# A change to a kernel

A Trainium2 kernel in raw Bass. Each change is traced through the code before it is run; then its result is given, and at the end why.

## The inputs

From the reference program:

~~~python
D_MODEL = 2048
BATCH = 1
SEQ = 512
DEPTH = 1
DEC_BATCH = 8
DEC_SEQ = 4
PAST_LEN = 4096
PAGE_SIZE = 128
N_META = 16
H_A = 4
DH_A = 128
D_A = H_A * DH_A
H_IDX = 16
D_IDX = 64
TOPK_MAX = 256
N_BUCKETS = 32
MAX_DIST = 128
Q_BLOCK = 128
H_B = 12
P_B = 64
D_B = H_B * P_B
N_B = 128
G_B = 2
CONV_W = 4
CONV_B = D_B + 2 * G_B * N_B
H_C = 6
DK_C = 128
DV_C = 128
D_C = H_C * DV_C
CONV_C = 2 * H_C * DK_C + H_C * DV_C
D_MIX = D_A + D_B + D_C
D_FF = 4 * D_MODEL
CHUNK = 64
EPS = 1e-6
ATTN_SCALE = DH_A ** -0.5
IDX_SCALE = (H_IDX * D_IDX) ** -0.5
SPLIT_SIZES = (D_A, D_A, D_A, H_IDX * D_IDX, D_IDX, H_IDX, D_B, CONV_B, H_B, CONV_C, D_C, H_C, H_C)
N_IN = sum(SPLIT_SIZES)
kernel_name = "hybrid_dsa_ssd_gdn_decode_step"
~~~

The reference program's inputs, by name, type and shape:

~~~text
x_prompt: float32 [1, 512, 2048]
x_sample: float32 [8, 4, 2048]
cache_k: float32 [1, 320, 128, 4, 128]
cache_v: float32 [1, 320, 128, 4, 128]
cache_kidx: float32 [1, 320, 128, 64]
page_table: int32 [8, 32]
state_ssm_conv: float32 [1, 8, 3, 1280]
state_ssm: float32 [1, 8, 12, 64, 128]
state_gdn_conv: float32 [1, 8, 3, 2304]
state_gdn: float32 [1, 8, 6, 128, 128]
meta_tokens: float32 [16, 2048]
rel_bias: float32 [32, 4]
norm_mix: float32 [1, 2048]
w_in: float32 [1, 2048, 7784]
q_norm: float32 [1, 128]
k_norm: float32 [1, 128]
ssm_conv_w: float32 [1, 4, 1280]
ssm_conv_b: float32 [1, 1280]
ssm_dt_bias: float32 [1, 12]
ssm_A_log: float32 [1, 12]
ssm_D: float32 [1, 12]
ssm_norm: float32 [1, 768]
gdn_conv_w: float32 [1, 4, 2304]
gdn_dt_bias: float32 [1, 6]
gdn_A_log: float32 [1, 6]
gdn_norm: float32 [1, 128]
w_out: float32 [1, 2048, 2048]
norm_mlp: float32 [1, 2048]
w_up: float32 [1, 2048, 8192]
w_down: float32 [1, 8192, 2048]
~~~

## The kernel

This version passes the check below. Parts that the changes do not touch are left out, as marked.

~~~python
from collections import namedtuple
from contextlib import ExitStack
import numpy as np
import concourse.bass as bass
from concourse import mybir
F32 = mybir.dt.float32
U32 = mybir.dt.uint32
I32 = mybir.dt.int32
ALU = mybir.AluOpType
ACT = mybir.ActivationFunctionType
AX = mybir.AxisListType
AP = bass.AP
P = 128
D = 2048
KT = D // P
SEQ, META = 512, 16
TP = SEQ + META
DB, DT = 8, 4
TS = DB * DT
TOK = TP + TS
HALF = TOK // 2
NT = [128, 128, 128, 128, TOK - 512]
TAIL = NT[4]
TAILP = TP - 512
HA, DH = 4, 128
DA = HA * DH
HI, DI = 16, 64
# ... lines 28 to 83 left out
PARTS = 2
# ... lines 85 to 123 left out
class LoadAndNorm:
    def __init__(self, nc, dram, sb):
        self.nc, self.dram, self.sb = nc, dram, sb
    def enter(self, ctx, stage, ps):
        sem = lambda n: ctx.enter_context(self.nc.semaphore(f"ln_{n}"))
# ... lines 129 to 142 left out
    def lo_done(self, eng, k):
        if k % 2:
            eng.wait_ge(self.lo_odd, k // 2 + 1)
        else:
            eng.wait_ge(self.lo_even, k // 2 + 1)
# ... lines 148 to 237 left out
class ConvAhead:
    def __init__(self, nc, dram, sb, first_load):
        self.nc, self.dram, self.sb, self.at = nc, dram, sb, first_load + DIRECT[0]
    def enter(self, ctx, stored, staged):
        sem = lambda n: ctx.enter_context(self.nc.semaphore(f"ca_{n}"))
# ... lines 243 to 249 left out
        self.par_in, self.zeroed, self.laid, self.tapped, self.conv, self.silu, self.chain = (
            sem(n) for n in ("par_in", "zeroed", "laid", "tapped", "conv", "silu", "chain"))
# ... lines 252 to 290 left out
    def first_tap(self, act, job, evac, evicted):
# ... lines 292 to 295 left out
        if direct:
            rows = slice(R_CONV + P * DIRECT[m], R_CONV + P * (DIRECT[m] + 1))
            act.wait_ge(evac, evicted)
            act.dma_start(self.dram["projT"][rows, TP - 3:TOK], x[:, TP:RAW]).then_inc(self.tail_saved[m % 2], 16)
# ... lines 300 to 308 left out
    def taps(self, dve, job):
# ... lines 310 to 312 left out
        for i in range(1, 4):
            ins = dve.scalar_tensor_tensor(out=y, in0=x[:, i:i + YW], scalar=self.par[:, a, i:i + 1], in1=y,
                                           op0=ALU.mult, op1=ALU.add)
            if i < 3:
                ins.then_inc(self.chain, 1)
                dve.wait_ge(self.chain, 2 * j + i)
        ins.then_inc(self.conv, 1)
    def finish(self, act, job):
# ... lines 321 to 328 left out
        act.activation(x[:, 3 + TP:RAW].rearrange("p (b t) -> p b t", t=DT), src, ACT.Silu).then_inc(self.silu, 1)
# ... lines 330 to 337 left out
def project_in(nc, dram, sb, plan, tag, banks, side=None, front=None, ahead=None):
# ... lines 339 to 341 left out
    with ExitStack() as ctx:
        sem = lambda n: ctx.enter_context(nc.semaphore(f"{tag}_{n}"))
        stage = ctx.enter_context(nc.sbuf_tensor(f"{tag}_stage", [P, 4, CH], F32))
        ps = [ctx.enter_context(nc.psum_tensor(f"{tag}_ps{n}", [P, CH], F32)) for n in range(banks)]
        raw_in, hi_ready, split = ([sem(f"{n}{q}") for q in range(PARTS)] for n in ("raw_in", "hi_ready", "split"))
        product, stepped, evac = sem("product"), sem("stepped"), sem("evac")
# ... lines 348 to 377 left out
        def slot_free(eng, n):
            if n < 2:
                return
            if outputs(loads[n - 2]):
                eng.wait_ge(product, first_out[n - 1])
            else:
                eng.wait_ge(stepped, steps_until(n - 2))
        def low(eng, n):
            slot_free(eng, n)
            for q in range(PARTS):
                eng.wait_ge(raw_in[q], arrived(n))
                eng.wait_ge(hi_ready[q], n + 1)
                eng.tensor_tensor(f32r(ring[:, n % 2, 1, half_of(q, n)]), raw[:, q, whole(q, n)],
                                  ring[:, n % 2, 0, half_of(q, n)], ALU.subtract).then_inc(split[q], 1)
# ... lines 392 to 394 left out
        def _(sp):
            if front:
                front.sync(sp)
            for n, ld in enumerate(loads):
                half = ld.kn // PARTS
                for q in range(PARTS):
                    if n:
                        sp.wait_ge(split[q], n)
# ... lines 403 to 418 left out
        def _(pe):
            if front:
                front.tensor(pe)
            for n, ld in enumerate(loads):
# ... lines 423 to 425 left out
                def wait_for_split(k):
                    if k % half == 0:
                        pe.wait_ge(hi_ready[k // half], n + 1)
                        pe.wait_ge(split[k // half], n + 1)
                if ld.kind == "F":
                    for k in range(KT):
                        wait_for_split(k)
                        for a, x in ((0, 0), (0, 1), (1, 0)):
                            for y in range(2):
# ... lines 435 to 439 left out
                                if last:
                                    ins.then_inc(product, 1)
                        if side and k == KT // 2 - 1:
                            side.tensor(pe, 2 * n)
                else:
                    for m in range(5):
                        tok = slice(P * m, P * (m + 1)) if m < 4 else slice(TOK - P, TOK)
# ... lines 447 to 457 left out
                        if ld.step == 3:
                            ins.then_inc(product, 1)
# ... lines 460 to 464 left out
        def _(act):
# ... lines 466 to 482 left out
            for n, ld in enumerate(loads):
                for x in range(outputs(ld)):
                    b, at = first_out[n] + x, staged_until[n] + x
                    if strip(n) is not None:
                        act.wait_ge(product, b + 1)
# ... lines 488 to 496 left out
                    act.wait_ge(product, b + 1)
# ... lines 498 to 554 left out
class Chain:
    def __init__(self, eng, sem):
        self.eng, self.sem, self.n = eng, sem, 0
    def __call__(self, ins):
        self.n += 1
        ins.then_inc(self.sem, 1)
        self.eng.wait_ge(self.sem, self.n)
# ... lines 562 to 566 left out
def convolve(nc, dram, consts, sb):
    with ExitStack() as ctx:
        sem = lambda n: ctx.enter_context(nc.semaphore(n))
# ... lines 570 to 581 left out
        par_in, zeroed = sem("conv_par_in"), sem("conv_zeroed")
# ... lines 583 to 585 left out
        small_out, l3_turned, l3_out, saved, chain = (
# ... lines 587 to 590 left out
        before = lambda at: sum(f in nth for f in strips[0:at])
# ... lines 592 to 608 left out
        g_par_in, cleared, raw_in, g_chain, exp_u, ln_w, exp_b, rate_ready, g_ready, sums, cums, done = (
            sem(f"g_{n}") for n in ("par_in", "cleared", "raw_in", "chain", "exp_u", "ln_w", "exp_b", "rate_ready",
# ... lines 611 to 615 left out
        def _(sp):
# ... lines 617 to 629 left out
            for k, f in enumerate(own_at):
# ... lines 631 to 634 left out
                if k == 0:
                    sp.dma_start(state[:, :, :, :], dram["conv_state"]).then_inc(par_in, 16)
                    sp.dma_start(par[:, :, :], dram["conv_par"]).then_inc(par_in, 16)
# ... lines 638 to 652 left out
        def _(pool):
            pool.memset(raw[:, :, :], 0.0).then_inc(cleared, 1)
            pool.memset(xp[:, :, 0:3], 0.0).then_inc(zeroed, 1)
            pool.wait_ge(par_in, 32)
# ... lines 657 to 669 left out
        def _(act):
# ... lines 671 to 709 left out
            act.wait_ge(par_in, 32)
# ... lines 711 to 726 left out
        def _(dve):
# ... lines 728 to 783 left out
            dve.wait_ge(par_in, 32)
# ... lines 785 to 854 left out
def scans(nc, dram, consts, sb):
    with ExitStack() as ctx:
        sem = lambda n: ctx.enter_context(nc.semaphore(f"sc_{n}"))
# ... lines 858 to 897 left out
        def _(pe):
# ... lines 899 to 906 left out
            def states():
                for x, (kind, i) in enumerate(ITEMS):
                    tok = slice(P * i, P * (i + 1))
# ... lines 910 to 1262 left out
def scans_tail(nc, dram, sb):
    with ExitStack() as ctx:
        sem = lambda n: ctx.enter_context(nc.semaphore(f"tl_{n}"))
# ... lines 1266 to 1272 left out
        n, m, tok = TAIL, P, slice(512, TOK)
# ... lines 1274 to 1301 left out
        def _(sp):
# ... lines 1303 to 1319 left out
            sp.dma_start(tail[:, 0:DBm], dram["projN"][tok, N_ZB:N_ZB + DBm]).then_inc(tg["z_tail"], 16)
            sp.dma_start(tail[:, DBm:2 * DBm], dram["projN"][tok, N_ZC:N_ZC + DC]).then_inc(tg["z_tail"], 16)
# ... lines 1322 to 1330 left out
        def _(pool):
# ... lines 1332 to 1350 left out
            for k in range(2):
                own = c_own[:, k, 1, TAILP:TAILP + DT]
                pool.tensor_copy(c_own[:, k, 0, 0:TAILP], bcT[:, 2 + k, 512:TP])
                pool.tensor_copy(AP(tensor=own.tensor, offset=own.offset, ap=[list(own.ap[0]), [TAIL + DT, DB], [1, DT]]),
                                 bcT[:, 2 + k, TP:TOK].rearrange("p (b t) -> p b t", b=DB)).then_inc(s["c_ready"], 1)
# ... lines 1356 to 1484 left out
        def _(act):
# ... lines 1486 to 1513 left out
            def gating():
                for pair in ((0, 1), (2, 3)):
# ... lines 1516 to 1528 left out
                    tiles = slice(pair[0], pair[1] + 1)
                    act.wait_ge(tg["ss_c"], pair[1] + 1)
                    act.activation(ss[:, tiles, 0:2], ss[:, tiles, 0:2], ACT.Sqrt, bias=sb["eps"][:, 0:1], scale=1.0 / 384
                                   ).then_inc(tg["root"], 1)
                    act.activation(ss[:, tiles, 2:8], ss[:, tiles, 2:8], ACT.Sqrt, bias=sb["eps"][:, 0:1], scale=1.0 / DK
# ... lines 1534 to 1537 left out
        def _(dve):
            s_step, d_step = Chain(dve, s["chain"]), Chain(dve, d["chain"])
# ... lines 1540 to 1636 left out
            def gating():
                step = Chain(dve, tg["chain"])
# ... lines 1639 to 1657 left out
def gate_and_norm(nc, dram, sb):
    with ExitStack() as ctx:
        sem = lambda n: ctx.enter_context(nc.semaphore(f"gn_{n}"))
        mix, ss, yb, yc = sb["mix"], sb["gate_ss"], sb["y_ssd"], sb["y_gdn"]
# ... lines 1662 to 1664 left out
        names = ("silu", "gated", "norm_c_done", "sq_b", "sq_c", "ss_c", "root", "normed", "turned", "out", "chain")
# ... lines 1666 to 1674 left out
        def _(act):
# ... lines 1676 to 1684 left out
            for i in range(5):
                m = NT[i]
                for g in range(3):
                    c = 3 * i + g
                    act.wait_ge(s["turned"], c + 1)
                    act.activation(mix[:, 4 * g:4 * g + 4, P * i:P * i + m], ps[c % 8][:, :, 0:m], ACT.Copy
# ... lines 1691 to 1703 left out
        def _(dve):
            step = Chain(dve, s["chain"])
# ... lines 1706 to 1731 left out
KB = 12
UNITS = D // P
TM = TOK - META
UW = KB * P
HM = (TOK - META) // 2
def kept_half(h):
    return slice(h * HM, (h + 1) * HM)
def in_time(*streams):
    due = [next(stream, None) for stream in streams]
    while any(at is not None for at in due):
        who = min((at, n) for n, at in enumerate(due) if at is not None)[1]
        due[who] = next(streams[who], None)
AS_FROM, AS_PER = (12.0, 24.0, 50.5, 89.0, 122.5, 156.0), (0.75, 1.65, 2.4, 2.1, 2.1, 3.0)
FIRST_UNIT, UNIT = 2.0, 10.6
def when(phase, r):
# ... lines 1747 to 1752 stand in the diff
    return logits_at(i, h) + (1.5 if i == 0 else 2.8 if i == 4 else 2 * AS_PER[i + 1])
def attend_and_project(nc, dram, consts, sb):
    with ExitStack() as ctx:
        sem = lambda n: ctx.enter_context(nc.semaphore(f"ao_{n}"))
        sbuf = lambda n, s: ctx.enter_context(nc.sbuf_tensor(f"ao_{n}", s, F32))
        psum = lambda n: ctx.enter_context(nc.psum_tensor(f"ao_{n}", [P, CH], F32))
        att, qz = sbuf("att", [P, 9, TOK]), sbuf("qz", [P, 8, 2, TP])
        qT, kT, kiT = att[:, 0:HA, :], att[:, HA:2 * HA, :], att[:, 2 * HA, :]
        v_tok, wi, toe, causal = sbuf("v_tok", [P, 5, DA]), sbuf("wi", [P, 5, HI]), sbuf("toe", [P, HA, 640]), sbuf("causal", [P, P])
        qi4, wq, sel, selw = sbuf("qi4", [P, P]), sbuf("wq", [P, 2]), sbuf("sel", [P, META]), sbuf("selw", [P, 2, META])
        mix = sb["mix"]
        reused, relu = mix[:, :, :].rearrange("p k t -> p (k t)"), sbuf("relu", [P, 2, TP])
        bm, lg = (reused[:, 2 * TP * x:2 * TP * (x + 1)].rearrange("p (x t) -> p x t", x=2) for x in range(2))
        outT = reused[:, 4 * TP:8 * TP].rearrange("p (h t) -> p h t", h=HA)
        xin = reused[:, 8 * TP:8 * TP + 4 * TM].rearrange("p (x t) -> p x t", x=4)
        sc, best = sbuf("sc", [P, 3, TP]), sbuf("best", [P, 2, 8])
        mx, den, pT = sbuf("mx", [P, 2]), sbuf("den", [P, 2]), sbuf("pT", [P, 2, 512])
        mh = sbuf("mh", [P, 2, KB, TM])
        ring, raw = sbuf("ring", [P, 2, 2, UW]), sbuf("raw", [P, PARTS, UW // PARTS])
# ... lines 1772 to 1783 stand in the diff
        rows, keys = [P, P, P, P, TAILP], [P * (i + 1) for i in range(4)] + [TP]
        blocks = lambda i: [(P * b, min(P, keys[i] - P * b)) for b in range(i + 1)]
        relus = lambda i, h: HI * (i - 1) + h
        half_of = lambda q: slice(UW // PARTS * q, UW // PARTS * (q + 1))
        WIDE = TP // 2
        wide = ((0, slice(0, WIDE)), (1, slice(WIDE, TP)))
# ... lines 1790 to 1801 left out
        def freed(eng, use):
# ... lines 1803 to 1805 left out
            if kind == "i":
                eng.wait_ge(s["relu_out"], relus(i, h) + 1)
            elif kind == "w":
                eng.wait_ge(s["relu_out"], relus(4, 0) + 2 * h + 2)
            elif kind == "s":
                eng.wait_ge(s["sums_out"], 1)
            else:
# ... lines 1813 to 1823 stand in the diff
        block = ctx.enter_context(nc.Block())
        @block.sync
        def _(sp):
            new = dram["projN"]
            flat = lambda name: (dram[name].rearrange("a b t h d -> (a b t) (h d)") if len(dram[name].shape) == 5
                                 else dram[name].rearrange("a b t d -> (a b t) d"))
            w_rows = dram["w_out"][0, DA:, :].rearrange("(q k p) n -> q p k n", q=PARTS, p=P)
            x_t = dram["xT"].rearrange("p (k t) -> p k t", k=KT)
            def weights():
                for n in range(UNITS):
                    yield unit_at(n - 2) + 4 if n > 1 else 0.0
                    for q in range(PARTS):
                        if n:
                            sp.wait_ge(split[q], n)
                        sp.dma_start(raw[:, q, :].rearrange("p (k w) -> p k w", k=KB // PARTS),
                                     w_rows[q][:, :, P * n:P * (n + 1)]).then_inc(raw_in[q], 16)
# ... lines 1840 to 1854 stand in the diff
                    tok = slice(P * i, P * i + NT[i])
                    sp.dma_start(wi[0:NT[i], i, :], new[tok, N_WI:N_WI + HI]).then_inc(s["wi_in"], 16)
                sp.dma_start(att[:, 0:2 * HA, :], att_t[:, 0:2 * HA, :]).then_inc(s["qk_in"], 16)
                skew = dram["skew"]
                for h in range(HA):
                    src = AP(tensor=skew.tensor, offset=skew[h].offset + 127, ap=[[767, P], [1, 640]])
                    sp.dma_start(toe[:, h, :], src).then_inc(s["toe_in"], 16)
                for i in range(5):
                    tok = slice(P * i, P * i + NT[i])
                    sp.dma_start(v_tok[0:NT[i], i, :], new[tok, N_V:N_V + DA]).then_inc(s["v_in"], 16)
                for hh in range(8):
                    sp.dma_start(wq[META * hh:META * (hh + 1), :], new[512:TP, N_WI + 2 * hh:N_WI + 2 * hh + 2]
                                 ).then_inc(s["wq_in"], 16)
            def inputs():
                yield 80.0
                for dst, tok, c, n in (("v_prompt", slice(0, TP), N_V, DA), ("v_sample", slice(TP, TOK), N_V, DA),
                                       ("kidx_prompt", slice(0, TP), N_KI, DI), ("kidx_sample", slice(TP, TOK), N_KI, DI)):
                    sp.dma_start(flat(dst), new[tok, c:c + n]).then_inc(s["copied"], 16)
            def x_tiles():
                for n in range(UNITS + 4):
                    if n >= 4:
                        yield unit_at(n - 3) + 5
                        sp.wait_ge(s["added"], 2 * (n - 3))
                        sp.dma_start(x_t[:, n - 4, META:], xin[:, n % 4, :]).then_inc(x_out[n % 4], 16)
                    if n < UNITS:
                        yield 13.0 + n if n < 4 else unit_at(n - 3) + 8
# ... lines 1881 to 1888 stand in the diff
            for h in range(HA):
                sp.dma_start(dram["mixT"][:, TOK * h:TOK * h + TP], outT[:, h, :]).then_inc(sb["mix_saved"], 16)
            sp.wait_ge(s["copied"], 64)
            for n in range(4):
                sp.wait_ge(x_out[n], 16 * UNITS // 4)
        @block.tensor
        def _(pe):
            def weights():
                for n in range(UNITS):
                    for k in range(KB):
                        yield unit_at(n) + UNIT / KB * k
                        if k % (KB // PARTS) == 0:
                            pe.wait_ge(hi_ready[k // (KB // PARTS)], n + 1)
# ... lines 1902 to 1908 stand in the diff
                                first, last = k == 0 and a == b == 0, k == KB - 1 and a == 1
                                if first and n >= 2:
                                    pe.wait_ge(s["added"], 2 * (n - 2) + half + 1)
                                ins = pe.matmul(w_ps[2 * (n % 2) + half][:, 0:HM], w, f32r(mh[:, b, k, kept_half(half)]),
                                                start=first, stop=last)
                                if last:
                                    ins.then_inc(s["product"], 1)
            def scores():
                for due, kind, i, h in order:
                    yield due
                    step = (kind, i, h)
                    n = rows[i]
                    q = slice(P * i, P * i + n)
                    for x in range(spans[step]):
# ... lines 1923 to 1934 stand in the diff
                    elif kind == "w":
                        pe.wait_ge(s["qi4_ready"], 2)
                        for ps, part in both(step):
                            last = pe.matmul(ps[:, 0:WIDE], qi4[half, :], kiT[half, part], start=True, stop=True)
                    elif kind == "s":
                        pe.wait_ge(s["w_scaled"], 2)
# ... lines 1941 to 1962 left out
            def values():
                for c in range(5 * HA):
# ... lines 1965 to 1968 left out
                    if c == 0:
                        pe.wait_ge(s["v_in"], 16 * 5)
# ... lines 1971 to 1973 left out
                        last = pe.matmul(o_ps[:, h, 0:n], v_tok[0:kn, b, DH * h:DH * (h + 1)],
                                         pT[0:kn, c % 2, n * b:n * (b + 1)], start=(b == 0), stop=(b == i))
                    last.then_inc(s["pv"], 1)
            in_time(scores(), turns_of_weights(), values(), weights())
        @block.scalar
# ... lines 1979 to 1996 stand in the diff
                                   ).then_inc(s["qi4_ready"], 1)
            def positive():
                for due, kind, i, h in order:
                    step = (kind, i, h)
                    if kind == "i":
# ... lines 2002 to 2027 left out
                        act.wait_ge(s["pv"], c - 1)
                    last = act.activation(pT[:, c % 2, 0:n * min(i + 1, 4)], t_ps[:, 0:n * min(i + 1, 4)], ACT.Copy)
                    if i == 4:
                        last = act.activation(pT[0:n, c % 2, 4 * n:5 * n], t_ps[0:n, 4 * n:5 * n], ACT.Copy)
                    last.then_inc(s["pT_out"], 1)
# ... lines 2033 to 2047 stand in the diff
                        pool.wait_ge(hi_ready[q], n + 1)
                        pool.tensor_tensor(f32r(ring[:, n % 2, 1, half_of(q)]), raw[:, q, :],
                                           ring[:, n % 2, 0, half_of(q)], ALU.subtract
                                           ).then_inc(split[q], 1)
            def biased():
                for c in range(5 * HA):
                    i, h = c // HA, c % HA
                    n, L = rows[i], keys[i]
                    yield logits_at(i, h) - 3.5
# ... lines 2057 to 2077 stand in the diff
            def sums():
                for n in range(UNITS):
                    yield unit_at(n + 1) + 3.0
                    dve.wait_ge(x_in[n % 4], 16 * (n // 4 + 1))
                    for half in range(2):
                        dst = xin[:, n % 4, kept_half(half)]
# ... lines 2084 to 2093 stand in the diff
                    mix_tile(k)
                dve.wait_ge(s["wi_in"], 16 * 5)
                dve.wait_ge(s["par_in"], 32)
                for i in range(5):
                    step(dve.tensor_scalar(wi[0:NT[i], i, :], wi[0:NT[i], i, :], float(HI * DI) ** -0.5, None, ALU.mult))
                yield when(1, 2)
                dve.wait_ge(s["wq_in"], 16 * 8)
                for p in range(2):
                    dve.tensor_scalar(selw[:, p, :], sel[:, :], wq[:, p:p + 1], float(HI * DI) ** -0.5, ALU.mult, ALU.mult
                                      ).then_inc(s["w_scaled"], 1)
# ... lines 2104 to 2142 left out
            def attend():
# ... lines 2144 to 2154 left out
                for i in range(1, 5):
                    n = rows[i]
                    x = sc[0:n, i % 3, 0:keys[i]]
                    for r in range(TOPP // 8):
# ... lines 2159 to 2163 left out
                        if i == 3 and r == 10:
# ... lines 2165 to 2170 left out
                            step(dve.tensor_tensor(sc[0:TAILP, 1, 512:TP], sc[0:TAILP, 1, 512:TP], causal[0:TAILP, 0:TAILP],
# ... lines 2172 to 2194 left out
            in_time(inputs(), attend(), sums())
# ... lines 2196 to 2211 left out
def rows_of(segment):
    return slice(TS * segment, TS * (segment + 1))
def sample_constants():
    r = np.arange(NROW)
    tok, h = r // HA, r % HA
    b, t = tok // DT, tok % DT
# ... lines 2218 to 2221 left out
    toks = np.concatenate([j[:, None] == tok[None, :], np.where(np.arange(DT)[None, :] > j[:, None] % DT, NEG, 0.0),
# ... lines 2223 to 2226 left out
def sample_scores(nc, dram, consts, sb):
    with ExitStack() as ctx:
        sem = lambda n: ctx.enter_context(nc.semaphore(f"ss_{n}"))
# ... lines 2230 to 2233 left out
        raw, laid = sbuf("raw", [P, GR, 2, 4 * DI]), sbuf("laid", [P, 2, 4, 2, DI])
        qs, qbd = sbuf("qs", [P, HI, TS]), sbuf("qbd", [P, 4, 2, HI, DT])
        kn, wi = sbuf("kn", [DT, DB, DI]), sbuf("wi", [TS, HI])
# ... lines 2237 to 2240 left out
        names = ("par_in", "q_in", "chain", "offs_ready", "laid", "q_ready", "w_turned", "w_ready", "turned", "kiT_ready",
# ... lines 2242 to 2248 left out
        def _(sp):
            for q in range(4):
                sp.dma_start(pt_i[32 * q:32 * (q + 1), :], dram["pages_q"][q].partition_broadcast(32)
                             ).then_inc(s["par_in"], 16)
            sp.dma_start(sb["c_rows"][:, :], consts["c_rows"]).then_inc(s["par_in"], 16)
            sp.dma_start(sb["c_toks"][:, :], consts["c_toks"]).then_inc(s["par_in"], 16)
            for x in range(2):
                src = dram["projT"][0:HI * DI, TP:TOK].rearrange("(h d) t -> d h t", d=DI)
                sp.dma_start(qs[64 * x:64 * (x + 1), :, :], src).then_inc(s["q_in"], 16)
            sp.dma_start(kn[:, :, :], dram["projN"][TP:TOK, N_KI:N_KI + DI].rearrange("(b s) d -> s b d", s=DT)
                         ).then_inc(s["q_in"], 16)
            sp.dma_start(wi[:, :], dram["projN"][TP:TOK, N_WI:N_WI + HI]).then_inc(s["q_in"], 16)
# ... lines 2261 to 2273 left out
        def _(dve):
            step = Chain(dve, s["chain"])
            dve.wait_ge(s["par_in"], 96)
# ... lines 2277 to 2282 left out
            for x in range(2):
                half = slice(64 * x, 64 * (x + 1))
# ... lines 2285 to 2287 left out
            step(dve.tensor_scalar(wi[:, :], wi[:, :], float(HI * DI) ** -0.5, None, ALU.mult))
# ... lines 2289 to 2387 left out
class Choose:
    def __init__(self, nc, dram, sb):
        self.nc, self.dram, self.sb = nc, dram, sb
    def enter(self, ctx, attend):
        names = ("in", "sq", "chain", "summed", "root", "normed", "turned", "out", "saved")
# ... lines 2393 to 2397 left out
    def vector(self, dve):
        s, sb, gains, ss, ps = self.s, self.sb, self.gains, self.ss, self.ps
        chosen, step = Chain(dve, self.chosen), Chain(dve, s["chain"])
        sc, best, idx, qkv = sb["ssc"], sb["best"], sb["idx"], sb["s_qkv"]
        qk3 = qkv[:, 0:2 * DA].rearrange("p (h e) -> p h e", h=8)
        for r in range(TOPS // 8):
            now = slice(8 * r, 8 * r + 8)
# ... lines 2405 to 2427 left out
    def sync(self, sp, n, stored):
        s, sb, dram = self.s, self.sb, self.dram
        if n == 16:
# ... lines 2431 to 2433 left out
            sp.dma_start(sb["s_qkv"][:, :], dram["projN"][TP:TOK, 0:3 * DA]).then_inc(s["in"], 16)
# ... lines 2435 to 2505 left out
class AttendSample:
# ... lines 2507 to 2509 left out
    def enter(self, ctx):
# ... lines 2511 to 2546 left out
        self.qk_in = [ctx.enter_context(nc.semaphore(f"as_qk_in{n}")) for n in range(3)]
# ... lines 2548 to 2559 left out
    def gpsimd(self, pool):
# ... lines 2561 to 2576 left out
        for h in range(HA):
            pool.dma_start(self.dram["mixT"][:, TOK * h + TP:TOK * (h + 1)], self.oT[:, h, :]).then_inc(
                self.sb["gathered"][RING + 8], 16)
        pool.wait_ge(self.sb["gathered"][RING + 8], 16 * HA)
    def sync(self, sp, n):
# ... lines 2582 to 2602 left out
        if 0 <= i < 5:
            tok = slice(P * i, P * i + NT[i])
# ... lines 2605 to 2609 left out
            sp.dma_start(self.qk[i % 3][0:NT[i], :], self.dram["projN"][tok, 0:2 * DA]).then_inc(self.qk_in[i % 3], 16)
# ... lines 2611 to 2613 left out
            for x in range(2):
                sp.dma_start(self.ki2[i % 3][0:NT[i], x, :], self.dram["projN"][tok, N_KI:N_KI + DI]).then_inc(self.qk_in[i % 3], 16)
# ... lines 2616 to 2736 left out
    def scalar(self, act, place):
# ... lines 2738 to 2769 left out
        if place % 2 == 1 and 0 <= i < 5:
            act.wait_ge(self.qk_in[i % 3], 48 * (i // 3 + 1))
# ... lines 2772 to 2852 left out
KA = DA // P
PIECE = 1024
# ... lines 2855 to 2868 left out
    at = {"11": 2, "12": 0, "21": 1, "22": 3, "sum": 4, "spare": 5}
# ... lines 2870 to 2872 left out
        at = {"11": at["spare"], "12": at["11"], "21": at["sum"], "22": at["21"], "sum": at["12"], "spare": at["22"]}
    return out
def output_and_mlp(nc, dram, sb):
    with ExitStack() as ctx:
        sem = lambda n: ctx.enter_context(nc.semaphore(f"om_{n}"))
# ... lines 2878 to 2885 left out
        (mix_in, mix_hi, mix_lo, hi, lo, tile_done, added, sq_ready, summed, sums_done, rooted, rstd_ready, base, t_made, plain_hi, plain_lo,
         t_hi, prepared, s_done, product, copied, joined, scaled, squared, h_made, h_hi, h_lo, hid_out, gathered, tm_turned, tm_out) = (
            sem(n) for n in ("mix_in", "mix_hi", "mix_lo", "hi", "lo", "tile_done", "added", "sq_ready", "summed", "sums_done",
# ... lines 2889 to 2893 left out
        mix = flat[:, 3 * PIECE:3 * PIECE + KA * TM].rearrange("p (r t) -> p r t", t=HM)
# ... lines 2895 to 2917 left out
        def slot_free(eng, n):
            if n >= SLOTS:
                if n - SLOTS < OUT_PIECES:
                    eng.wait_ge(tile_done, 2 * (n - SLOTS + 1))
                else:
                    eng.wait_ge(product, n - SLOTS - OUT_PIECES + 1)
# ... lines 2924 to 2928 left out
        def source_ready(eng, n):
            if n < OUT_PIECES:
                eng.wait_ge(raw_in[n % 3], 16 * (n // 3 + 1))
                return
            q, idx = divmod(n - OUT_PIECES, 7)
            if NAMES[idx][0] == "S":
                eng.wait_ge(s_done, 4 * q + {"S1": 1, "S3": 2, "S2": 3, "S4": 4}[NAMES[idx]])
            else:
                eng.wait_ge(raw_in[slots[q][NAMES[idx]]], landed[q, NAMES[idx]])
        block = ctx.enter_context(nc.Block())
        @block.sync
        def _(sp):
# ... lines 2941 to 2949 left out
            def load(q, name):
                mh, kh = int(name[0]) - 1, int(name[1]) - 1
# ... lines 2952 to 2981 left out
            def store_hidden(j):
                sp.wait_ge(h_lo, 2 * (j + 1))
                for a in range(2):
                    sp.dma_start(hid[:, j // GJ, :, a, j % GJ, :], hsplit[:, a, :, :]).then_inc(hid_out, 16)
            def load_hidden(g, c):
                slot, half = home(g, c)
                if g < 2:
                    sp.wait_ge(product, 7 * (UPS - 1) + MOVES.index(slot) + 1)
                else:
                    sp.wait_ge(product, 7 * (UPS + IPS * (g - 1) - 1) + MOVES.index(c) + 1)
# ... lines 2992 to 2999 left out
            for part in range(4):
                sp.dma_start(x[:, 4 * part:4 * part + 4, :], x_t[:, 4 * part:4 * part + 4, META:]).then_inc(x_in[part], 16)
            for n in range(2, OUT_PIECES):
                load_out(n)
                if n % 2:
                    part = n // 2 - 1
                    sp.wait_ge(added, 4 * (part + 1))
                    sp.dma_start(x_t[:, 4 * part:4 * part + 4, META:], x[:, 4 * part:4 * part + 4, :]).then_inc(x_saved[part], 16)
            for q in range(QUADS):
                loads(q)
                if q == 0:
                    sp.wait_ge(added, 16)
                    sp.dma_start(x_t[:, 12:16, META:], x[:, 12:16, :]).then_inc(x_saved[3], 16)
                if 2 <= q < UPS + 2:
                    store_hidden(q - 2)
                if q == UPS + 1:
                    sp.wait_ge(x_saved[1], 16)
                    sp.dma_start(x[:, 4:8, :], x_t[:, 4:8, META:]).then_inc(x_back[1], 16)
# ... lines 3018 to 3028 left out
        def _(pe):
# ... lines 3030 to 3035 left out
            def out_tile(t):
# ... lines 3037 to 3039 left out
                if t >= 3:
                    pe.wait_ge(added, t - 2)
# ... lines 3042 to 3050 left out
            def bank_ready(q, idx):
                up, b = q < UPS, 7 * (q - UPS)
                if idx == 0:
                    if q == 0:
                        pe.wait_ge(added, KT)
                    elif q == 1:
                        pe.wait_ge(rooted, 1)
                    elif q < UPS + 2:
                        pe.wait_ge(copied, 5 * (q - 2) + 5)
# ... lines 3060 to 3063 left out
                elif idx == 2:
                    pe.wait_ge(copied, 5 * q + 1) if up else pe.wait_ge(gathered, b + 1)
                elif idx == 3 and q:
                    pe.wait_ge(joined, 3 * (q - 1) + 3) if q <= UPS else pe.wait_ge(gathered, b - 7 + 6)
                elif idx == 4:
                    pe.wait_ge(copied, 5 * q + 2) if up else pe.wait_ge(gathered, b + 3)
                elif idx == 5:
                    pe.wait_ge(copied, 5 * q + 3) if up else pe.wait_ge(gathered, b + 4)
                elif idx == 6:
                    pe.wait_ge(copied, 5 * q + 4) if up else pe.wait_ge(gathered, b + 5)
            def up_product(q, idx):
# ... lines 3075 to 3086 left out
                last.then_inc(product, 1)
            def down_product(q, idx):
# ... lines 3089 to 3102 left out
                last.then_inc(product, 1)
# ... lines 3104 to 3126 left out
        def _(dve):
# ... lines 3128 to 3154 left out
            def add_tile(t):
# ... lines 3156 to 3158 left out
                dve.tensor_tensor(tile2(t), tile2(t), ps[:, b:b + 2, 0:HM], ALU.add).then_inc(added, 1)
            def combos(n):
                tp, even, odd = temp(n), tile2(2 * n), tile2(2 * n + 1)
                g0, g1 = sb["g_mlp"][:, 2 * n:2 * n + 1], sb["g_mlp"][:, 2 * n + 1:2 * n + 2]
                dve.wait_ge(added, 2 * n + 2)
# ... lines 3164 to 3192 left out
            def join(q, idx):
                if idx == 1:
                    dve.wait_ge(product, 7 * q + 2)
                    dve.wait_ge(copied, 5 * q + 1)
                    if q:
                        dve.wait_ge(h_lo, 2 * q)
# ... lines 3199 to 3201 left out
                elif idx == 4:
                    dve.wait_ge(copied, 5 * q + 4)
                    dve.tensor_tensor(hs[:, H22, :], u3, p5, ALU.add).then_inc(joined, 1)
                elif idx == 5:
                    dve.wait_ge(product, 7 * q + 6)
                    dve.tensor_tensor(hs[:, H12, :], ps[:, 4, 0:HM], u2, ALU.add).then_inc(joined, 1)
            def hidden_scaled(q):
                dve.wait_ge(copied, 5 * q + 5)
# ... lines 3210 to 3221 left out
            def hidden_lows(q):
                dve.wait_ge(h_hi, 2 * q + 2)
                dve.tensor_tensor(f32r(hsplit[:, 1, 0, :]), hs[:, 0, :], hsplit[:, 0, 0, :], ALU.subtract).then_inc(h_lo, 1)
                dve.tensor_tensor(f32r(hsplit[:, 1, 1:7, :]), hs[:, 2:8, :], hsplit[:, 0, 1:7, :], ALU.subtract
                                  ).then_inc(h_lo, 1)
            def gather(q, idx):
# ... lines 3228 to 3230 left out
                dve.wait_ge(product, 7 * q + idx + 1)
# ... lines 3232 to 3237 left out
            for k in range(KA):
# ... lines 3239 to 3242 left out
                else:
                    dve.tensor_tensor(f32r(mix_row(1, 6)), mix[:, 6, :], mix_row(0, 6), ALU.subtract)
                    dve.tensor_tensor(f32r(mix_row(1, 7)), mix[:, 7, :], mix_row(0, 7), ALU.subtract).then_inc(mix_lo, 1)
# ... lines 3246 to 3299 left out
        def _(act):
# ... lines 3301 to 3304 left out
            def square(t):
                act.wait_ge(added, t + 1)
# ... lines 3307 to 3309 left out
            def plain_highs(n):
                g0, g1 = sb["g_mlp"][:, 2 * n:2 * n + 1], sb["g_mlp"][:, 2 * n + 1:2 * n + 2]
                act.wait_ge(added, 2 * n + 2)
# ... lines 3313 to 3325 left out
            def copy_out(q, idx):
                dst = {0: p1, 2: u2, 3: p5, 4: u3, 6: hs[:, H21, :]}[idx]
                act.wait_ge(product, 7 * q + idx + 1)
                if q:
                    act.wait_ge(joined, 3 * (q - 1) + {0: 1, 2: 3, 3: 2, 4: 2, 6: 3}[idx])
                if idx == 6 and q:
                    act.wait_ge(h_lo, 2 * q)
                if q == 0 and idx in (4, 6):
                    act.wait_ge(x_saved[3 if idx == 4 else 1], 16)
                act.activation(dst, ps[:, bank_of(q, idx), 0:HM], ACT.Copy).then_inc(copied, 1)
# ... lines 3336 to 3338 left out
            def hidden_highs(q):
# ... lines 3340 to 3345 left out
                act.activation(f32r(hsplit[:, 0, 0, :]), hs[:, 0, :], ACT.Copy).then_inc(h_hi, 1)
                act.activation(f32r(hsplit[:, 0, 1:7, :]), hs[:, 2:8, :], ACT.Copy).then_inc(h_hi, 1)
            high(0)
            act.wait_ge(mix_in, 16)
            for k in range(KA):
                if k < 3:
                    act.activation(f32r(hc[:, 2 * k:2 * k + 2, 0, 7, :]), mix[:, 2 * k:2 * k + 2, :], ACT.Copy).then_inc(mix_hi, 1)
                else:
                    act.activation(f32r(mix_row(0, 6)), mix[:, 6, :], ACT.Copy)
                    act.activation(f32r(mix_row(0, 7)), mix[:, 7, :], ACT.Copy).then_inc(mix_hi, 1)
# ... lines 3356 to 3389 left out
def build(nc, dram, consts):
    with ExitStack() as ctx:
# ... lines 3392 to 3433 left out
        with ExitStack() as mixers:
# ... lines 3435 to 3440 left out
            with ExitStack() as inputs:
# ... lines 3442 to 3453 left out
                sb["mix"] = handed.enter_context(nc.sbuf_tensor("mix", [P, KB, TOK], F32, side="right"))
# ... lines 3455 to 3511 left out
~~~

## The check

Each version is built for the chip and then run in the instruction-level simulator with its race detector on. The run must end, and the outputs must be finite and agree with the reference within bounds. A version can fail by a data race, a semaphore race, a deadlock, NaN or inf, wrong values, a read of memory that it has not written, or a refusal by the build. The simulator fills memory that was never written with NaN and refuses most reads of bytes that still belong to an earlier tile.

## Change 1, to the kernel above

~~~diff
--- before.py
+++ after.py
@@ -1747,6 +1747,8 @@
     return AS_FROM[phase] + AS_PER[phase] * r
 def unit_at(n):
     return FIRST_UNIT + UNIT * n
+def highs_at(n):
+    return (4.0, 9.5)[n] if n < 2 else unit_at(n - 1) + 1.0
 def logits_at(i, h):
     return when(0, 4 * h + 1.2) if i == 0 else when(i + 1, 4 * h + 1.7) if i < 4 else when(5, 1 + h)
 def weights_at(i, h):
@@ -1772,12 +1774,13 @@
         s_ps, t_ps, o_bank = [psum("s0"), psum("s1")], psum("t"), psum("o")
         o_ps = o_bank[:, :].rearrange("p (h d) -> p h d", h=HA)
         w_ps = [psum(f"w{n}") for n in range(4)]
-        names = ("par_in", "wi_in", "v_in", "qi_in", "toe_in", "wq_in", "ki_in", "qk_in", "chain", "copied", "w_scaled",
+        names = ("par_in", "wi_in", "v_in", "toe_in", "wq_in", "ki_in", "qk_in", "chain", "copied", "w_scaled",
                  "qi4_ready", "blank",
                  "relu_out", "acc", "mask_ready", "bm_ready", "lg_ready", "lg_out", "exp_ready", "p_ready", "p_turned",
                  "pT_out", "pv", "o_out", "score", "sums_out",
-                 "h_hi", "lo_even", "lo_odd", "product", "added")
+                 "h_hi", "h_lo", "product", "added")
         s = {n: sem(n) for n in names}
+        qi_in = [sem(f"qi_in{n}") for n in range(3)]
         x_in, x_out = ([sem(f"{n}{q}") for q in range(4)] for n in ("x_in", "x_out"))
         raw_in, hi_ready, split = ([sem(f"{n}{q}") for q in range(PARTS)] for n in ("raw_in", "hi_ready", "split"))
         f32r = lambda ap: ap.bitcast(F32R)
@@ -1813,11 +1816,7 @@
                 eng.wait_ge(s["lg_out"], HA * i + h + 1)
         bank = lambda step: s_ps[first_use[step] % 2]
         both = lambda step: [(s_ps[(first_use[step] + x) % 2], part) for x, part in wide]
-        def lo_done(eng, k):
-            if k % 2:
-                eng.wait_ge(s["lo_odd"], k // 2 + 1)
-            else:
-                eng.wait_ge(s["lo_even"], k // 2 + 1)
+        QUERY_COLS = ((slice(P, 2 * P),), (slice(2 * P, 3 * P),), (slice(3 * P, TP),))
         def slot_free(eng, n):
             if n >= 2:
                 eng.wait_ge(s["product"], 2 * (n - 1))
@@ -1840,15 +1839,20 @@
                     if n == 0:
                         first_inputs()
                     if n == 1:
+                        queries(1)
+                        queries(2)
                         late_inputs()
             def first_inputs():
                 att_t = dram["attT"].rearrange("p (x t) -> p x t", x=9)
                 sp.dma_start(att[:, 2 * HA, :], att_t[:, 2 * HA, :]).then_inc(s["ki_in"], 16)
                 sp.dma_start(causal[:, :], consts["c_causal"]).then_inc(s["par_in"], 16)
                 sp.dma_start(sel[:, :], consts["c_sel"]).then_inc(s["par_in"], 16)
+                queries(0)
+            def queries(n):
                 heads = dram["projT"][0:HI * DI, 0:TP].rearrange("(k x p) t -> x p k t", x=2, p=DI)
-                for x in range(2):
-                    sp.dma_start(qz[DI * x:DI * (x + 1), :, x, :], heads[x]).then_inc(s["qi_in"], 16)
+                for tok in QUERY_COLS[n]:
+                    for x in range(2):
+                        sp.dma_start(qz[DI * x:DI * (x + 1), :, x, tok], heads[x][:, :, tok]).then_inc(qi_in[n], 16)
             def late_inputs():
                 att_t = dram["attT"].rearrange("p (x t) -> p x t", x=9)
                 for i in range(5):
@@ -1881,8 +1885,7 @@
                         if n >= 4:
                             sp.wait_ge(x_out[n % 4], 16 * (n // 4))
                         if n == 0:
-                            sp.wait_ge(s["lo_even"], KB // 2)
-                            sp.wait_ge(s["lo_odd"], KB // 2)
+                            sp.wait_ge(s["h_lo"], KB)
                         sp.dma_start(xin[:, n % 4, :], x_t[:, n, META:]).then_inc(x_in[n % 4], 16)
             in_time(weights(), inputs(), x_tiles())
             sp.wait_ge(s["o_out"], 5)
@@ -1902,7 +1905,7 @@
                             pe.wait_ge(split[k // (KB // PARTS)], n + 1)
                         if n == 0:
                             pe.wait_ge(s["h_hi"], k + 1)
-                            lo_done(pe, k)
+                            pe.wait_ge(s["h_lo"], k + 1)
                         for a, b in ((0, 0), (0, 1), (1, 0)):
                             w = f32r(ring[:, n % 2, a, P * k:P * (k + 1)])
                             for half in range(2):
@@ -1923,12 +1926,12 @@
                         freed(pe, first_use[step] + x)
                     if step == order[0][1:]:
                         pe.wait_ge(s["ki_in"], 16)
-                        pe.wait_ge(s["qi_in"], 32)
                     if kind == "h" and i == h == 0:
                         pe.wait_ge(s["qk_in"], 16)
                     half = slice(DI * (h % 2), DI * (h % 2 + 1))
                     if kind == "i":
                         if h == 0:
+                            pe.wait_ge(qi_in[i - 1], 32)
                             pe.wait_ge(s["blank"], 2 * i)
                         last = pe.matmul(bank(step)[:, 0:keys[i]], qz[:, h // 2, h % 2, q], kiT[:, 0:keys[i]],
                                          start=True, stop=True)
@@ -1979,18 +1982,18 @@
         def _(act):
             def weights():
                 for k in range(KB):
-                    yield 0.5 + 0.75 * k
+                    yield 0.5 + 0.7 * k
                     act.activation(f32r(mh[:, 0, k, :]), mix[:, k, META:], ACT.Copy).then_inc(s["h_hi"], 1)
             def highs():
                 for n in range(UNITS):
-                    yield unit_at(n - 1) + 1.0 if n else 1.0
+                    yield highs_at(n)
                     slot_free(act, n)
                     for q in range(PARTS):
                         act.wait_ge(raw_in[q], 16 * (n + 1))
                         act.activation(f32r(ring[:, n % 2, 0, half_of(q)]), raw[:, q, :], ACT.Copy).then_inc(hi_ready[q], 1)
             def inputs():
                 yield 26.0
-                act.wait_ge(s["qi_in"], 32)
+                act.wait_ge(qi_in[2], 32)
                 for x in range(2):
                     rows_of_x = slice(DI * x, DI * (x + 1))
                     act.activation(qi4[rows_of_x, :].rearrange("p (k t) -> p k t", k=8), qz[rows_of_x, :, x, 512:TP], ACT.Copy
@@ -2033,15 +2036,9 @@
             in_time(weights(), highs(), inputs(), positive(), exps(), turned_out())
         @block.gpsimd
         def _(pool):
-            def tiles():
-                for k in range(0, KB, 2):
-                    yield 0.5 + 0.75 * k
-                    pool.wait_ge(s["h_hi"], k + 1)
-                    pool.tensor_tensor(f32r(mh[:, 1, k, :]), mix[:, k, META:], mh[:, 0, k, :], ALU.subtract
-                                       ).then_inc(s["lo_even"], 1)
             def lows():
                 for n in range(UNITS):
-                    yield unit_at(n - 1) + 1.0 if n else 1.0
+                    yield highs_at(n)
                     slot_free(pool, n)
                     for q in range(PARTS):
                         pool.wait_ge(raw_in[q], 16 * (n + 1))
@@ -2057,21 +2054,20 @@
                     pool.wait_ge(s["mask_ready"], i + 1)
                     if c == 0:
                         pool.wait_ge(s["toe_in"], 64)
-                        pool.wait_ge(s["lo_even"], KB // 2)
-                        pool.wait_ge(s["lo_odd"], KB // 2)
+                        pool.wait_ge(s["h_lo"], KB)
                     if c >= 2:
                         pool.wait_ge(s["lg_out"], c - 1)
                     pool.tensor_tensor(bm[0:n, c % 2, 0:L], toe[0:n, h, 512 - P * i:512 - P * i + L], sc[0:n, i % 3, 0:L],
                                        ALU.add).then_inc(s["bm_ready"], 1)
             def blanks():
                 for i in range(1, 4):
-                    yield 0.1 if i == 1 else 8.1 + 0.1 * i
+                    yield 0.1 if i == 1 else 11.0 + 0.1 * i
                     if i == 2:
-                        pool.wait_ge(s["lo_even"], KB // 2)
+                        pool.wait_ge(split[PARTS - 1], 2)
                     for x in range(2):
                         pool.memset(qz[DI * (1 - x):DI * (2 - x), :, x, P * i:P * (i + 1)], 0.0).then_inc(s["blank"], 1)
                     pool.wait_ge(s["blank"], 2 * i)
-            in_time(blanks(), tiles(), lows(), biased())
+            in_time(blanks(), lows(), biased())
         @block.vector
         def _(dve):
             step = Chain(dve, s["chain"])
@@ -2084,10 +2080,9 @@
                         dve.wait_ge(s["product"], 2 * n + half + 1)
                         dve.tensor_tensor(dst, dst, w_ps[2 * (n % 2) + half][:, 0:HM], ALU.add).then_inc(s["added"], 1)
             def mix_tile(k):
-                if k % 2:
-                    dve.wait_ge(s["h_hi"], k + 1)
-                    dve.tensor_tensor(f32r(mh[:, 1, k, :]), mix[:, k, META:], mh[:, 0, k, :], ALU.subtract
-                                      ).then_inc(s["lo_odd"], 1)
+                dve.wait_ge(s["h_hi"], k + 1)
+                dve.tensor_tensor(f32r(mh[:, 1, k, :]), mix[:, k, META:], mh[:, 0, k, :], ALU.subtract
+                                  ).then_inc(s["h_lo"], 1)
             def inputs():
                 for k in range(KB):
                     yield 0.4 + 0.75 * k
~~~

### Trace

1. Hunks in order.
 - `highs_at(n)` is new: 4.0, 9.5, then `unit_at(n - 1) + 1.0`.
 - Semaphores: `qi_in`, `lo_even`, `lo_odd` leave; `h_lo` and three `qi_in[n]` arrive.
 - `lo_done` is replaced by `QUERY_COLS`: columns 128:256, 256:384, 384:528 of `qz`.
 - sync: `queries(0)` closes `first_inputs`; `queries(1)` and `queries(2)` precede `late_inputs`. The `xin` guard becomes `h_lo >= KB`.
 - tensor: unit 0 waits on `h_lo`; the query wait moves to `h == 0` of each "i" block.
 - scalar: new due times; the `qi4` copy waits on `qi_in[2]`.
 - gpsimd: `tiles` is gone; `lows` uses `highs_at`; `biased` waits on `h_lo`; `blanks` moves to 11.x with a wait on `split[PARTS - 1]`.
 - vector: `mix_tile` makes all 12 low tiles `mh[:, 1, k, :]`.

2. Query loads. `heads[x][:, :, tok]` is [64, 8, n], and so is `qz[DI*x:DI*(x+1), :, x, tok]`: partition, head pair, token, with partitions in dim 0. For n = 0, 1, 2 the widths are 128, 128, 144. Each `QUERY_COLS[n]` holds one slice, so each semaphore gets two DMAs, 32 in all. The Trainium skill states that only the full increment says the data landed; `pe.wait_ge(qi_in[i - 1], 32)` and `act.wait_ge(qi_in[2], 32)` ask for the full sum of both transfers, so neither can be met by one alone.

3. Are columns 0:128 of `qz`, no longer loaded, read? The "i" matmul reads `q = slice(P*i, P*i+n)`. `relus(i, h) = HI*(i-1)+h` and `blanks` over 1..3 show that "i" blocks have i of 1 to 3: columns 128:256, 256:384, 384:512. The `qi4` copy reads 512:528 on `rows_of_x` of plane x, which is the loaded half. The last load, 384:528, covers i = 3 and the tail, and both readers wait on `qi_in[2]`. No printed reader touches 0:128.

4. The other halves for "i": the matmul reads all 128 partitions. Plane x = 0 has partitions 0:64 loaded and 64:128 blanked; plane 1 the opposite. The memsets and the DMAs write disjoint partitions in every plane, so they need no mutual order. PE waits `blank >= 2*i`: 2, 4, 6, with two increments per i and a Pool wait after each pair, so the counts are exact. The PE wait stands at h = 0; heads 1 to 15 follow on the same queue provided that `order`, whose construction is left out, keeps h = 0 first; the blank wait there has the same dependence.

5. `mh` lows. DVE runs k = 0..11: waits `h_hi >= k+1`, reads `mix[:, k, META:]` and `mh[:, 0, k, :]`, writes `mh[:, 1, k, :]`, increments `h_lo`. A single producer, in order, ends at 12. PE at n = 0 waits `h_hi >= k+1` and `h_lo >= k+1` before reading both parts of tile k. Later units run after it. The operands are all SBUF with partition start 0, and the f32r output is the form the odd tiles used.

6. Reuse of `mix`: `bm` is written by Pool at c = 0 and `xin` by DMA. Both wait `h_lo >= 12`. The twelfth DVE subtract has completed, and it waited for `h_hi >= 12`, so the Scalar reads of `mix` are finished too. With Pool no longer reading `mix`, the removed even half leaves no reader uncovered.

7. Deadlock: Pool's program order. Dues: blanks 1 at 0.1; lows(0) at 4.0; biased c = 0 at `when(0, 1.2) - 3.5` = 12.9 - 3.5 = 9.4; lows(1) at 9.5; blanks 2 and 3 at 11.2 and 11.3; biased c = 1 at 15.9 - 3.5 = 12.4; lows(2) at 13.6. Formerly lows(1) stood at 3.0, ahead of biased c = 0. Now biased c = 0 comes first. Can what it needs depend on lows(1)?

8. Biased c = 0 needs `mask_ready >= 1`, `toe_in >= 64`, `h_lo >= 12`. `toe_in` is issued in `late_inputs`, behind the unit 1 loads, which need `split[q] >= 1`: that is lows(0), earlier on Pool. lows(0) needs `raw_in >= 16` (first on sync) and `hi_ready >= 1` (Scalar at 4.0, behind activations without a wait on Pool). `h_lo` needs only Scalar and DVE and, through highs(0), the unit 0 loads. So these two close.
 `mask_ready` comes from DVE's `attend`, whose opening lines are left out. DVE's inputs before it wait on `wi_in` and `par_in`, both issued before sync blocks at unit 2 (due 6.0, `split >= 2`). If it also needed the first relu of block i = 1, the waits of PE's step for that are `ki_in`, `qi_in[0]` and `blank >= 2`, all issued or done before lows(1). No printed path from the first mask to `split >= 2` exists.

9. Scalar at 9.5: highs(1) waits `raw_in >= 32`. The unit 1 loads need `split >= 1` only, so Scalar does not block on Pool's biased c = 0. Then lows(1) gets `hi_ready >= 2`, gives `split = 2`, and sync resumes with unit 2. `slot_free` does nothing for n < 2. For n = 2, `product >= 2` is PE's unit 0, which needs `split >= 1` and the `h_lo` counts.

10. blanks 2 waits `split[1] >= 2`. Both lows(1) instructions stand before it in Pool's order (9.5 < 11.2), so it is a wait on work already issued, satisfied on completion. Could PE block on `blank >= 4` ahead of something Pool needs before 11.2? Pool's needs there are the first mask, `toe_in`, `h_lo`, and highs(1). A Scalar relu of block 2 with a due time under 9.5 would close a ring. The order list is left out, but `when(phase, r)` puts phase 0 at 12.0 and phase 1 at 24.0, and i = 1 has sixteen heads before i = 2, so nothing printed puts block 2 there. PE's unit 1 weights at 12.6 need `split >= 2`, already issued without PE.

11. Sync order: the unit 2 wait at 6.0 holds back what stands behind it, `x_tiles` (13.0) and `inputs` (80.0) among it. `queries(1)` and `queries(2)` stand before it, so `qi_in[1]` and `qi_in[2]` arrive without lows(1). The `qi4` copy at 26.0 and PE blocks 2 and 3 therefore find their data.

12. Ring slots: lows(1) and highs(1) write slot 1; `raw` for unit 2 is overwritten only after `split >= 2`, which follows the Scalar read through `hi_ready` and the Pool read itself. Moving the dues changes none of these waits. Semaphores grow by one (three removed, four added); the Trainium skill gives 256 per core, and the live total cannot be formed from the printed lines. No memory is added.

13. Names: `QUERY_COLS` and `qi_in` are defined ahead of the block; `queries` is bound before `in_time` runs. Every printed use of `s["qi_in"]`, `lo_even`, `lo_odd` and `lo_done` in this function is replaced.

14. Forecast: the version should pass. The riskiest new access is the PE read of `qz` for blocks 2 and 3 after the later loads, closed by `pe.wait_ge(qi_in[i - 1], 32)` beside the `blank` wait. The remaining doubt is a ring through the reordered Pool stream by way of left-out due times.

Verdict before the run: it passes the check (chance of passing: 85 in 100).

### Result

The version passed the check. It also gave the right result on a Trainium2 chip.

## Why change 1 passed

A near version failed with a data race:

~~~text
RaceCondition: Serialization hazard (Pool instruction with Q7 core 4 writing SBUF partitions 64-79 then Pool instruction with Q7 core 0 writing SBUF partitions 64-79): the earlier instruction is Pool instruction #459 and engine Pool is only synchronized with Pool instructions through #456 when the current instruction issues; two Q7 cores both reading, or both writing, the same 16 SBUF partitions at the same time can corrupt data and hang the Pool engine (seen on trn2 hardware). Make the Pool engine wait for the earlier instruction's completion before it issues the current one.
Earlier instruction:
[cut]
~~~

From that version to this one:

~~~diff
--- before.py
+++ after.py
@@ -2064,5 +2064,5 @@
                     yield 0.1 if i == 1 else 11.0 + 0.1 * i
                     if i == 2:
-                        pool.wait_ge(s["h_lo"], KB)
+                        pool.wait_ge(split[PARTS - 1], 2)
                     for x in range(2):
                         pool.memset(qz[DI * (1 - x):DI * (2 - x), :, x, P * i:P * (i + 1)], 0.0).then_inc(s["blank"], 1)
~~~

The weak place is the first `blanks` memset for i = 2. With x = 0 it writes `qz[DI:2 * DI, ...]`, start partition 64, so Q7 core 0 writes partitions 64-79. `lows` writes `ring` on 128 partitions from start 0, so core 4 writes 64-79. By due times Pool runs lows(0) at 4.0, the first `biased` at 9.4, lows(1) at 9.5 and this memset at 11.2.

The rule comes from the message: Pool must wait for the earlier instruction's completion when different cores write the same 16 partitions. The GPSIMD page supports it, since consecutive Pool instructions are not a barrier between cores.

In the near version `pool.wait_ge(s["h_lo"], KB)` waits on increments made by DVE, which say nothing about lows(1). Pool was known complete only through #456, so #459 was open; likely it is lows(1)'s last subtract, as the message's pair is cut. Here `pool.wait_ge(split[PARTS - 1], 2)` waits on that subtract's own increment.

Before the change, `lo_even` was raised by Pool's own `tiles`, the last due at 8.0 before the memset at 8.3, so the old wait drained Pool. Elsewhere `pool.wait_ge(s["blank"], 2 * i)` separates each memset pair from what follows.

The trace in hindsight. The forecast was right, but the deciding hazard was never asked about. Step 10 came nearest: it found that `split[1] >= 2` follows lows(1), "satisfied on completion", yet tested it only for deadlock, not for what that completion protects between Q7 cores. Step 14 put the risk in PE's read of `qz`; the near run put it in Pool's write.

Steps 7 and 9 recount correctly: 9.4, 9.5, 11.2, 12.4, 13.6 and `raw_in >= 32`.

Steps 4, 8 and 10 leaned on left-out lines: the building of `order` and the opening of `attend`. The pass settles the deadlock doubts in the simulator, and the chip run finished with the right result.

To carry over. When a Pool wait is replaced or Pool work is moved to another engine, check that a Pool instruction with a different start partition still waits on the completion of the preceding Pool instruction touching the same partitions, and not only on another engine's semaphore whose increments do not follow that completion.
